# Stick-breaking attention (second layer): evacuation of the sample stream's new-key weights and transposed outputs moved from the Vector engine to the Scalar engine

A Trainium2 kernel in raw Bass, reviewed for correctness before it was run.

## The reference

~~~python
import math
import jax, jax.numpy as jnp
from jax import lax
import numpy as np
D_MODEL = 1024
BATCH = 1
SEQ = 512
DEPTH = 2
DEC_BATCH = 8
DEC_SEQ = 16
PAST_LEN = 1024
CHUNK = 64
Q_BLOCK = 128
N_A_LAYERS = max(1, DEPTH // 2)
N_B_LAYERS = DEPTH - N_A_LAYERS
DH_A = 64
H_A = D_MODEL // (2 * DH_A)
DV_A = 2 * DH_A
H_B = 16
DH_B = D_MODEL // H_B
D_FF = ((8 * D_MODEL + 3 * 256 - 1) // (3 * 256)) * 256
ROPE_THETA = 10000.0
EPS = 1e-6
kernel_name = 'yoco_diffattn_stickbreaking_stream_step'
def rms_norm(x, g):
    xf = x.astype(jnp.float32)
    y = xf * lax.rsqrt(jnp.mean(xf * xf, axis=-1, keepdims=True) + EPS)
    return (y * g.astype(jnp.float32)).astype(x.dtype)
def rope(x, pos):
    half = DH_A // 2
    inv = ROPE_THETA ** (-jnp.arange(half, dtype=jnp.float32) / half)
    ang = pos.astype(jnp.float32)[:, None] * inv[None, :]
    cos = jnp.cos(ang)[None, :, None, None, :]
    sin = jnp.sin(ang)[None, :, None, None, :]
    xf = x.astype(jnp.float32)
    x1, x2 = xf[..., :half], xf[..., half:]
    out = jnp.concatenate([x1 * cos - x2 * sin, x2 * cos + x1 * sin], axis=-1)
    return out.astype(x.dtype)
def diff_attention(q, k, v, lam, q_pos0):
    Tq, Tk = q.shape[1], k.shape[1]
    scale = DH_A ** -0.5
    outs = []
    for start in range(0, Tq, Q_BLOCK):
        stop = min(start + Q_BLOCK, Tq)
        last = q_pos0 + stop - 1
        k_end = min(Tk, (last // CHUNK + 1) * CHUNK)
        qb, kb, vb = q[:, start:stop], k[:, :k_end], v[:, :k_end]
        s = jnp.einsum('bqhcd,bkhcd->bhcqk', qb, kb).astype(jnp.float32) * scale
        q_chunk = (q_pos0 + jnp.arange(start, stop)) // CHUNK
        k_chunk = jnp.arange(k_end) // CHUNK
        mask = k_chunk[None, :] <= q_chunk[:, None]
        p = jax.nn.softmax(jnp.where(mask, s, -jnp.inf), axis=-1)
        w = p[:, :, 0] - lam * p[:, :, 1]
        outs.append(jnp.einsum('bhqk,bkhd->bqhd', w.astype(v.dtype), vb))
    return jnp.concatenate(outs, axis=1)
def stick_breaking_attention(q, k, v, q_pos0):
    Tq, Tk = q.shape[1], k.shape[1]
    scale = DH_B ** -0.5
    outs = []
    for start in range(0, Tq, Q_BLOCK):
        stop = min(start + Q_BLOCK, Tq)
        k_end = max(1, min(Tk, q_pos0 + stop - 1))
        qb, kb, vb = q[:, start:stop], k[:, :k_end], v[:, :k_end]
        z = jnp.einsum('bqhd,bkhd->bhqk', qb, kb).astype(jnp.float32) * scale
        q_pos = q_pos0 + jnp.arange(start, stop)
        mask = jnp.arange(k_end)[None, :] < q_pos[:, None]
        log_1m = jnp.where(mask, jax.nn.log_sigmoid(-z), 0.0)
        suffix = lax.cumsum(log_1m, axis=3, reverse=True) - log_1m
        a = jnp.where(mask, jnp.exp(jax.nn.log_sigmoid(z) + suffix), 0.0)
        outs.append(jnp.einsum('bhqk,bkhd->bqhd', a.astype(v.dtype), vb))
    return jnp.concatenate(outs, axis=1)
def swiglu(h, w_gate_up, w_down):
    gu = h @ w_gate_up
    g, u = gu[..., :D_FF], gu[..., D_FF:]
    return (jax.nn.silu(g) * u) @ w_down
def diff_attn_layer(h, past_k, past_v, pos0, w_qkv, g_q, g_k, lam_p, g_sub, w_o, lam_init):
    B, T, _ = h.shape
    nqk = H_A * 2 * DH_A
    qkv = h @ w_qkv
    q = qkv[..., :nqk].reshape(B, T, H_A, 2, DH_A)
    k = qkv[..., nqk:2 * nqk].reshape(B, T, H_A, 2, DH_A)
    v = qkv[..., 2 * nqk:].reshape(B, T, H_A, DV_A)
    pos = pos0 + jnp.arange(T, dtype=jnp.int32)
    q = rope(rms_norm(q, g_q), pos)
    k = rope(rms_norm(k, g_k), pos)
    k_all = k if past_k is None else jnp.concatenate([past_k, k], axis=1)
    v_all = v if past_v is None else jnp.concatenate([past_v, v], axis=1)
    lp = lam_p.astype(jnp.float32)
    lam = jnp.exp(jnp.sum(lp[0] * lp[1])) - jnp.exp(jnp.sum(lp[2] * lp[3])) + lam_init
    o = diff_attention(q, k_all, v_all, lam, pos0)
    o = rms_norm(o, g_sub) * (1.0 - lam_init)
    return o.reshape(B, T, H_A * DV_A) @ w_o, k, v
def shared_kv(x, kv_norm_g, w_kv_s):
    B, T, _ = x.shape
    kv = rms_norm(x, kv_norm_g) @ w_kv_s
    k = kv[..., :H_B * DH_B].reshape(B, T, H_B, DH_B)
    v = kv[..., H_B * DH_B:].reshape(B, T, H_B, DH_B)
    return k, v
def stick_breaking_layer(h, k_all, v_all, pos0, w_q, w_o):
    B, T, _ = h.shape
    q = (h @ w_q).reshape(B, T, H_B, DH_B)
    o = stick_breaking_attention(q, k_all, v_all, pos0)
    return o.reshape(B, T, H_B * DH_B) @ w_o
def trunk(x, past_k_a, past_v_a, past_k_s, past_v_s, pos0,
          norm_mix_g, norm_ffn_g, w_qkv_a, q_norm_g_a, k_norm_g_a, lambda_a, subln_g_a, w_o_a,
          kv_norm_g, w_kv_s, w_q_b, w_o_b, w_gate_up, w_down):
    new_k_a, new_v_a = [], []
    k_s_new = v_s_new = k_s_all = v_s_all = None
    for i in range(DEPTH):
        h = rms_norm(x, norm_mix_g[i])
        if i < N_A_LAYERS:
            pk = None if past_k_a is None else past_k_a[i]
            pv = None if past_v_a is None else past_v_a[i]
            lam_init = 0.8 - 0.6 * math.exp(-0.3 * i)
            mix, nk, nv = diff_attn_layer(h, pk, pv, pos0, w_qkv_a[i], q_norm_g_a[i], k_norm_g_a[i],
                                          lambda_a[i], subln_g_a[i], w_o_a[i], lam_init)
            new_k_a.append(nk)
            new_v_a.append(nv)
        else:
            if i == N_A_LAYERS:
                k_s_new, v_s_new = shared_kv(x, kv_norm_g, w_kv_s)
                if past_k_s is None:
                    k_s_all, v_s_all = k_s_new, v_s_new
                else:
                    k_s_all = jnp.concatenate([past_k_s, k_s_new], axis=1)
                    v_s_all = jnp.concatenate([past_v_s, v_s_new], axis=1)
            j = i - N_A_LAYERS
            mix = stick_breaking_layer(h, k_s_all, v_s_all, pos0, w_q_b[j], w_o_b[j])
        x = x + mix
        x = x + swiglu(rms_norm(x, norm_ffn_g[i]), w_gate_up[i], w_down[i])
    return x, jnp.stack(new_k_a), jnp.stack(new_v_a), k_s_new, v_s_new
def setup_inputs(seed: int = 0) -> dict:
    key = jax.random.key(seed)
    ks = jax.random.split(key, 20)
    def nrm(k, shape, scale=1.0):
        return jax.random.normal(k, shape, jnp.float32) * scale
    qkv_cols = 2 * H_A * 2 * DH_A + H_A * DV_A
    return {
        'x_prompt': nrm(ks[0], (BATCH, SEQ, D_MODEL)),
        'x_sample': nrm(ks[1], (DEC_BATCH, DEC_SEQ, D_MODEL)),
        'cache_k_a': nrm(ks[2], (N_A_LAYERS, DEC_BATCH, PAST_LEN, H_A, 2, DH_A)),
        'cache_v_a': nrm(ks[3], (N_A_LAYERS, DEC_BATCH, PAST_LEN, H_A, DV_A)),
        'cache_k_s': nrm(ks[4], (DEC_BATCH, PAST_LEN, H_B, DH_B)),
        'cache_v_s': nrm(ks[5], (DEC_BATCH, PAST_LEN, H_B, DH_B)),
        'norm_mix_g': 1.0 + nrm(ks[6], (DEPTH, D_MODEL), 0.02),
        'norm_ffn_g': 1.0 + nrm(ks[7], (DEPTH, D_MODEL), 0.02),
        'w_qkv_a': nrm(ks[8], (N_A_LAYERS, D_MODEL, qkv_cols), D_MODEL ** -0.5),
        'q_norm_g_a': 1.0 + nrm(ks[9], (N_A_LAYERS, DH_A), 0.02),
        'k_norm_g_a': 1.0 + nrm(ks[10], (N_A_LAYERS, DH_A), 0.02),
        'lambda_a': nrm(ks[11], (N_A_LAYERS, 4, DH_A), 0.1),
        'subln_g_a': 1.0 + nrm(ks[12], (N_A_LAYERS, DV_A), 0.02),
        'w_o_a': nrm(ks[13], (N_A_LAYERS, H_A * DV_A, D_MODEL), (H_A * DV_A) ** -0.5),
        'kv_norm_g': 1.0 + nrm(ks[14], (D_MODEL,), 0.02),
        'w_kv_s': nrm(ks[15], (D_MODEL, 2 * H_B * DH_B), D_MODEL ** -0.5),
        'w_q_b': nrm(ks[16], (N_B_LAYERS, D_MODEL, H_B * DH_B), D_MODEL ** -0.5),
        'w_o_b': nrm(ks[17], (N_B_LAYERS, H_B * DH_B, D_MODEL), (H_B * DH_B) ** -0.5),
        'w_gate_up': nrm(ks[18], (DEPTH, D_MODEL, 2 * D_FF), D_MODEL ** -0.5),
        'w_down': nrm(ks[19], (DEPTH, D_FF, D_MODEL), D_FF ** -0.5),
    }
def reference(x_prompt, x_sample, cache_k_a, cache_v_a, cache_k_s, cache_v_s,
              norm_mix_g, norm_ffn_g, w_qkv_a, q_norm_g_a, k_norm_g_a, lambda_a, subln_g_a, w_o_a,
              kv_norm_g, w_kv_s, w_q_b, w_o_b, w_gate_up, w_down):
    weights = (norm_mix_g, norm_ffn_g, w_qkv_a, q_norm_g_a, k_norm_g_a, lambda_a, subln_g_a, w_o_a,
               kv_norm_g, w_kv_s, w_q_b, w_o_b, w_gate_up, w_down)
    y_prompt, k_a_prompt, v_a_prompt, k_s_prompt, v_s_prompt = trunk(
        x_prompt, None, None, None, None, 0, *weights)
    past_len = cache_k_s.shape[1]
    y_sample, k_a_sample, v_a_sample, k_s_sample, v_s_sample = trunk(
        x_sample, cache_k_a, cache_v_a, cache_k_s, cache_v_s, past_len, *weights)
    return (y_prompt, y_sample, k_a_prompt, v_a_prompt, k_s_prompt, v_s_prompt,
            k_a_sample, v_a_sample, k_s_sample, v_s_sample)
_drawn_inputs = setup_inputs
def setup_inputs(seed=0):
    import zlib
    import numpy as np
    out = dict(_drawn_inputs(seed))
    spreads = {}
    factors = {'norm_ffn_g': 3.348,
     'q_norm_g_a': 3.154,
     'subln_g_a': 4.008,
     'kv_norm_g': 8.28,
     'cache_k_s': 4.686}
    for name, (base, spread) in spreads.items():
        noise = np.random.default_rng([zlib.crc32(name.encode()), seed]).standard_normal(out[name].shape)
        drawn = base * np.exp(spread * noise) if base else spread * noise
        out[name] = __import__('jax').numpy.asarray(drawn.astype(out[name].dtype))
    for name, factor in factors.items():
        out[name] = (out[name] * factor).astype(out[name].dtype)
    return out
~~~

## The kernel before

This version passed the check below.

Parts that the change does not touch are left out, as marked.

~~~python
from contextlib import ExitStack
import numpy as np
import concourse.bass as bass
from concourse import mybir
F32 = mybir.dt.float32
F32R = mybir.dt.float32r
BF16 = mybir.dt.bfloat16
ALU = mybir.AluOpType
ACT = mybir.ActivationFunctionType
AX = mybir.AxisListType
P = 128
D = 1024
KT = D // P
SEQ, DEC_B, DEC_T, PAST = 512, 8, 16, 1024
TOK = SEQ + DEC_B * DEC_T
TT = TOK // P
HALF = TOK // 2
DH = 64
D_FF = ((8 * D + 3 * 256 - 1) // (3 * 256)) * 256
UC = 256
QB = SEQ // P
G = 2
KEYS = PAST + DEC_T
N_PAIRS = DEC_B * G
EPS = 1e-6
LAM_INIT = 0.2
SCALE = DH ** -0.5
NEG = -2.0 ** 100
CHUNKS = [8, 8, 6]
assert sum(CHUNKS) * P == D_FF
H = P // 2
M_QA, M_Q0, M_Q1, M_KA, M_KB, M_S, M_N = np.cumsum([0, P, P, P, H, H, DEC_T]).tolist()
C_ID, C_SEL, C_A, C_B, C_B0, C_COS, C_SIN, C_N = np.cumsum([0, P, 64, 1, 1, DEC_B, TT * 32, TT * 32]).tolist()
S_G, S_SUB, S_QK, S_LAM, S_N = np.cumsum([0, 5 * KT, 1, 2 * DH, 4 * DH]).tolist()
# ... lines 35 to 42 left out
def program(nc, a_x, a_w, a_ka, a_va, a_ks, a_vs, a_masks, a_const, a_small, o_y, o_ka, o_va, o_ks, o_vs):
    with ExitStack() as ctx:
        def sem(name):
            return ctx.enter_context(nc.semaphore(name))
        def sb(stack, name, shape, dt=F32):
            return stack.enter_context(nc.sbuf_tensor(name, shape, dt))
# ... lines 49 to 136 left out
        ps = ctx.enter_context(nc.psum_tensor("ps", [P, 8, 512], F32))
# ... lines 138 to 159 left out
        UNITS = u0
# ... lines 161 to 208 left out
        class Norm:
# ... lines 210 to 218 left out
            def hi(self, act, t, x_ready):
                act.wait_ge(*x_ready)
                nc.scalar.activation(h_hi[:, t, :], xT[:, t, :], ACT.Copy, scale=self.g(t)).then_inc(norm["hi"], 1)
            def lo(self, dve, t):
                dve.wait_ge(norm["hi"], self.n * KT + t + 1)
# ... lines 224 to 250 left out
            def root(self, act, bank):
                if self.cols:
# ... lines 253 to 255 left out
                    act.wait_ge(norm["cols"], 2 * self.col_n + 1)
                    nc.scalar.activation(rstd_col, rstd_col, ACT.Exp, scale=-0.5).then_inc(norm["cols"], 1)
                if self.rows:
                    act.wait_ge(norm["ms"], self.row_n + 1)
                    nc.scalar.activation(rstd_row.rearrange("p (h n) -> p h n", h=2), ps[:, bank:bank + 2, 0:HALF],
                                         ACT.Ln, bias=eps, scale=1.0 / D).then_inc(norm["ln"], 1)
                    act.wait_ge(norm["ln"], self.row_n + 1)
                    nc.scalar.activation(rstd_row, rstd_row, ACT.Exp, scale=-0.5).then_inc(norm["rstd"], 1)
        mix = sems("mix", "f d s hi lo sq sum")
        class PairNorm(Norm):
# ... lines 266 to 271 left out
            def split(self, i, p):
                group = {0: 1, 4: 2, 3: 3, 6: 3, 1: 4, 2: 4, 5: 4}[i]
                return mix["lo"], (self.i * 4 + p) * 4 + group
            def pair_act(self, act, p, between=None):
                m, e, o = self.i * 4 + p, xT[:, 2 * p, :], xT[:, 2 * p + 1, :]
                ge, go = self.g(2 * p), self.g(2 * p + 1)
                act.wait_ge(*self.x(p, 0))
                nc.scalar.activation(ha_hi[:, p, :], e[:, 0:HALF], ACT.Copy, scale=ge).then_inc(mix["hi"], 1)
                if m > 0:
                    act.wait_ge(mix["lo"], 4 * m)
                nc.scalar.activation(f11[:, :], e[:, 0:HALF], ACT.Copy, scale=ge).then_inc(mix["f"], 1)
                act.wait_ge(mix["d"], m + 1)
                nc.scalar.activation(hd_hi[:, p, :], fd[:, :], ACT.Copy, scale=ge).then_inc(mix["hi"], 1)
                self.square(act, 2 * p)
                act.wait_ge(*self.x(p, 1))
                nc.scalar.activation(f22[:, :], o[:, HALF:TOK], ACT.Copy, scale=go).then_inc(mix["f"], 1)
                nc.scalar.activation(ho_hi[:, p, :], o, ACT.Copy, scale=go).then_inc(mix["hi"], 1)
                if between is not None:
                    between()
                act.wait_ge(mix["s"], 3 * m + 3)
                nc.scalar.activation(hs_hi[:, :, p, :], fs[:, :, :], ACT.Copy).then_inc(mix["hi"], 1)
                if p < 3:
                    self.square(act, 2 * p + 1)
# ... lines 295 to 343 left out
        def first_unit(pe, h_ready):
            for i in range(KT // 2):
                pe.wait_ge(*((piece["lo"], i + 1) if i < 3 else (lo_done, 1)))
                pe.wait_ge(h_ready[0], i + 1)
                for t in range(TT):
                    last = token_product(t, 0, i)
                    if i == KT // 2 - 1:
                        last.then_inc(mm, 1)
        def token_unit(pe, ph, j, ev, free=None, k_done=None, between=None):
            pe.wait_ge(lo_done, split_count(ph, j))
            for t in range(TT):
# ... lines 355 to 363 left out
                if between is not None:
                    between(t)
        def token_evac(act, ph, m, dst, ev):
            for t in range(TT):
                act.wait_ge(mm, tiles_before(ph, 2 * m + 1) + (t + 1))
                nc.scalar.activation(dst(t), ps[:, t, :], ACT.Copy, scale=rstd_col[:, t:t + 1]).then_inc(ev, 1)
        def quarter(n):
            return work[:, 2 * n:2 * n + 2, :].rearrange("p a n -> p (a n)")\
# ... lines 372 to 374 left out
        NH = TT * UC // DH
# ... lines 376 to 392 left out
        def qk_root(act, j):
            act.wait_ge(qk["ms"], j + 1)
            nc.scalar.activation(rstd, sumsq, ACT.Ln, bias=eps, scale=1.0 / DH).then_inc(qk["ln"], 1)
            act.wait_ge(qk["ln"], j + 1)
            nc.scalar.activation(rstd, rstd, ACT.Exp, scale=-0.5).then_inc(qk["rstd"], 1)
        def qk_tevac(act, j):
            act.wait_ge(qk["tr"], j + 1)
# ... lines 400 to 540 left out
        N_F = sum(CHUNKS)
# ... lines 542 to 564 left out
        def gu_hi_block(act, g, j, i):
# ... lines 566 to 572 left out
            else:
                act.wait_ge(mm, tiles_before(unit_before(g), 3 if i < 4 else 4))
            nc.scalar.activation(s_hi[i][:, :, :], factor(j % 2, i), ACT.Copy).then_inc(hi_done, 1)
        def gu_lo_block(dve, g, j, i):
            dve.wait_ge(hi_done, split_count(g, j, i))
# ... lines 578 to 656 left out
        def copy_p1(act, v, s):
            act.wait_ge(prod, 7 * v + 1)
            if v > 1:
                act.wait_ge(ff["c21"], v - 1)
            nc.scalar.activation(p1[:, s, :], ps[:, 3 * s, 0:HALF], ACT.Copy).then_inc(ff["p1"], 1)
        def ffn_act(act, f, nm, hook):
            def copy_p5(v, s):
                act.wait_ge(prod, 7 * v + 3)
                if v > 1:
                    act.wait_ge(ff["c22"], v - 1)
                nc.scalar.activation(p5[:, s, :], ps[:, 3 * s + 2, 0:HALF], ACT.Copy).then_inc(ff["p5"], 1)
            def silu(v, s):
                act.wait_ge(ff["g0"], v + 1)
                act.wait_ge(ff["g1"], v + 1)
                nc.scalar.activation(sg[:, s, :], sg[:, s, :], ACT.Silu).then_inc(ff["silu"], 1)
            def split_gu(v, j):
                act.wait_ge(ff["gu"], v + 1)
                nc.scalar.activation(gu_hi[:, j, :], up[:, j % 2, :], ACT.Copy).then_inc(ff["hi"], 1)
            for c, n, g, d, v in chunks(f):
                gu_hi_block(act, g, 0, 4)
# ... lines 677 to 866 left out
        RING_A = "x0 x1 extra work0 work1 raw1 w_hi0 w_lo0 w_hi1 w_lo1".split()
        RING_B = "x0 x1 extra raw1 w_hi0 w_lo0 work0 work1 w_hi1 w_lo1".split()
# ... lines 869 to 875 left out
        STEPS = KT * QB
        B_N, B_O, B_SUB, B_PT, B_PS, B_PV = 2, 3, 3, (4, 3), 5, 7
        OT_C, WN_C = 2 * P, 3 * P
        landing = sems("ring", "r0 r1 r2 r3 r4 r5 r6 r7 r8 r9 nz")
        class Attention:
# ... lines 881 to 906 left out
            @staticmethod
            def wait(eng, which, value):
                if value > 0:
                    eng.wait_ge(which, value)
            def loads(self, sp_, part, free):
                s = self.s
                for o in cache_order[part]:
# ... lines 914 to 921 left out
                    src = self.ka[2 * n + h, :, :] if kind == "k" else self.va[n, :, h * 2048:(h + 1) * 2048]
                    sp_.dma_start(dst, src).then_inc(landed, 16)
            def pool(self, pool, begin):
                for w in begin:
# ... lines 926 to 944 left out
            def pe_ps(self, k):
                pe, s = nc.tensor, self.s
                t, i = divmod(k, QB)
                n = (i + 1) * P
                self.wait(pe, s["pz" if self.b else "px"], k)
                for c in range(2):
                    d = slice(c * DH, (c + 1) * DH)
# ... lines 952 to 960 left out
            def pe_pt(self, k, r):
# ... lines 962 to 965 left out
                if self.pt_bank(k, r) == B_O:
                    self.wait(pe, s["oev"], (k + 1) // 2)
                for e, (c, j) in enumerate(self.blocks(k, r)):
                    src = (pp if self.b else pw)[:, k % 2, c, j * P:(j + 1) * P]
                    last = nc.tensor.transpose(ps[:, self.pt_bank(k, r), e * P:(e + 1) * P], src, ident)
                last.then_inc(s["pt"], 1)
            def pe_pv(self, k):
# ... lines 973 to 975 left out
                if i == 0:
                    self.wait(pe, s["po"], t)
                q = slice(i * P, (i + 1) * P)
                m = P // self.maps
# ... lines 980 to 986 left out
            def pe_s(self, n, part=range(2)):
# ... lines 988 to 990 left out
                if 0 in part:
                    pe.wait_ge(s["q"], self.queries(n))
                    self.wait(pe, s["x"], n)
                if self.b and n == 0:
                    pe.wait_ge(kq["qev"], KT - 1)
                for h in part:
                    self.wait(pe, s[("wev", "wne")[h]], n)
                    kh, landed = self.piece("k", n, h)
                    kh = kh.rearrange("p (t c) -> p t c", t=4)
# ... lines 1000 to 1006 left out
                if self.b and n == 0:
                    pe.wait_ge(kq["qev"], KT)
                self.wait(pe, s["wn"], n)
                self.wait(pe, s["o"], n - 1)
                for t in range(4):
                    out = ps[self.rows(t), B_N, 0:DEC_T]
# ... lines 1013 to 1025 left out
            def pe_wn(self, n):
# ... lines 1027 to 1030 left out
                first = PAST - n // G * DEC_T
                nc.tensor.transpose(ps[:, B_N, WN_C:WN_C + P], sp[:, g, first:first + P], ident).then_inc(s["w0"], 1)
            def pe_w2(self, n):
                pe, s, g = nc.tensor, self.s, n % G
# ... lines 1035 to 1038 left out
            def pe_v(self, n, part=range(2)):
# ... lines 1040 to 1058 left out
                if 1 not in part:
                    return
                pe.wait_ge(s["wn"], n + 1)
                for t in range(4):
                    last = nc.tensor.matmul(ps[self.rows(t), B_O, 0:P], swn[:, g, self.rows(t)],
# ... lines 1064 to 1066 left out
            def pe_o(self, n):
                s, g = self.s, n % G
                nc.tensor.wait_ge(s["oev"], n + 1)
                if n + 1 == N_PAIRS:
                    nc.tensor.wait_ge(s["wn"], N_PAIRS)
                    nc.tensor.wait_ge(s["o"], n)
                if self.b:
                    last = nc.tensor.transpose(ps[:, B_N, OT_C:OT_C + P], osb[:, g, :], ident)
                else:
                    last = nc.tensor.matmul(ps[:, B_N, OT_C:OT_C + 64], osb[:, g, :], sel[:, :], start=True, stop=True,
                                            skip_group_check=True)
                last.then_inc(s["otr"], 1)
            def pe_a(self, pe):
                self.pe_ps(0)
# ... lines 1081 to 1141 left out
            def act_pu(self, k):
                act, s, n = nc.scalar, self.s, (k % QB + 1) * P
                act.wait_ge(s["ps"], k + 1)
                self.wait(act, s["pw"], k - 1)
                nc.scalar.activation(self.odds(k, n), ps[:, B_PS:B_PS + 2, 0:n], ACT.Sigmoid, scale=-1.0)\
                    .then_inc(s["pu"], 1)
            def act_px(self, k):
                act, s, p, n = nc.scalar, self.s, k % 2, (k % QB + 1) * P
                if self.b:
                    act.wait_ge(s["ps"], k + 1)
                    z = ps[:, B_PS:B_PS + 2, 0:n]
                    self.wait(act, s["pt"], self.rounds(k - 1))
                    nc.scalar.activation(pp[:, p, :, 0:n], z, ACT.Sigmoid).then_inc(s["pz"], 1)
                else:
                    act.wait_ge(s["pm"], k + 1)
                    self.wait(act, s["pw"], k - 1)
                    for c in range(2):
                        last = nc.scalar.activation(pp[:, p, c, 0:n], ps[:, B_PS + c, 0:n], ACT.Exp,
# ... lines 1160 to 1164 left out
            def act_pt(self, k, r):
                act, s = nc.scalar, self.s
                act.wait_ge(s["pt"], self.rounds(k) + r + 1)
                if r == 0:
                    self.wait(act, s["pv"], k - 1)
                n = len(self.blocks(k, r))
                nc.scalar.activation(wt[:, k % 2, 4 * r:4 * r + n, :].rearrange("p b q -> p (b q)"),
                                     ps[:, self.pt_bank(k, r), 0:n * P], ACT.Copy).then_inc(s["pe"], 1)
            def dve_pt(self, k):
                s = self.s
                nc.vector.wait_ge(s["pt"], self.rounds(k) + 1)
                self.wait(nc.vector, s["pv"], k - 1)
                n = len(self.blocks(k, 0))
                nc.vector.tensor_copy(wt[:, k % 2, 0:n, :].rearrange("p b q -> p (b q)"),
                                      ps[:, self.pt_bank(k, 0), 0:n * P]).then_inc(s["pd"], 1)
            def act_po(self, t):
                act, s = nc.scalar, self.s
                act.wait_ge(s["pv"], QB * (t + 1))
                nc.scalar.activation(qkp[:, t, :], ps[:, B_PV, :], ACT.Copy).then_inc(s["po"], 1)
            def act_sx(self, n):
                act, s, g = nc.scalar, self.s, n % G
                if self.b:
                    act.wait_ge(s["s"], n + 1)
                    self.wait(act, s["p"], n)
                    nc.scalar.activation(sw[:, 0:KEYS], self.z, ACT.Sigmoid, scale=-1.0).then_inc(s["u"], 1)
                    self.wait(act, s["w2"], n - 1)
                    nc.scalar.activation(sp[:, g, 0:KEYS], self.z, ACT.Sigmoid).then_inc(s["x"], 1)
                else:
                    act.wait_ge(s["nm"], n + 1)
                    nc.scalar.activation(sp[:, g, 0:KEYS], self.z, ACT.Exp, bias=st[:, 16 + g:17 + g], scale=-1.0,
                                         accum_out=st[:, 18 + g:19 + g]).then_inc(s["x"], 1)
            def act_w1(self, n):
                s = self.s
                nc.scalar.wait_ge(s["w1"], n + 1)
                nc.scalar.activation(swt[n % G][:, 0:4, :].rearrange("p k c -> p (k c)"), ps[:, 0, :], ACT.Copy)\
                    .then_inc(s["wev"], 1)
            def act_w2(self, n):
                s = self.s
                nc.scalar.wait_ge(s["w2"], n + 1)
                nc.scalar.activation(swt[n % G][:, 4:8, :].rearrange("p k c -> p (k c)"), ps[:, 1, :], ACT.Copy)\
                    .then_inc(s["wne"], 1)
            def act_osb(self, n):
                act, s, g = nc.scalar, self.s, n % G
                act.wait_ge(s["pvs"], n + 1)
                if self.b:
                    last = nc.scalar.activation(osb[:, g, :], ps[:, B_O, 0:P], ACT.Copy)
                else:
                    act.wait_ge(s["rl"], n + 1)
                    last = nc.scalar.activation(osb[:, g, :], ps[:, B_O, 0:P], ACT.Copy, scale=st[:, 20 + g:21 + g])
                last.then_inc(s["oev"], 1)
            def act_hi(self, t):
                if t < KT - 1 or self.b:
                    nc.scalar.wait_ge(*((self.s["po"], t + 1) if self.b else (self.s["y"], t + 1)))
                nc.scalar.activation(o_hi[:, t, 0:SEQ], qkp[:, t, :], ACT.Copy).then_inc(self.s["hi"], 1)
            def act_his(self, g):
                t = slice(4 * g, 4 * g + 4)
                nc.scalar.activation(o_hi[:, t, SEQ:TOK], qks[:, t, :], ACT.Copy).then_inc(self.s["his"], 1)
            def act_a(self, act, begin, first, stored):
                for w in begin:
                    act.wait_ge(*w)
                self.act_px(0)
                self.act_sx(0)
                for n in range(N_PAIRS):
                    k = 2 * n
                    if n > 0:
                        self.act_osb(n - 1)
                        self.act_pt(k - 1, 0)
                    if n % 2 == 1:
                        self.act_pt(k, 0)
# ... lines 1234 to 1261 left out
                self.sub_ln(7)
                self.sub_sq(9)
                self.act_hi(6)
                self.sub_ln(8)
                act.wait_ge(self.s["y"], 8)
                self.act_his(0)
                act.wait_ge(self.s["y"], 9)
                self.act_hi(7)
                self.sub_ln(9)
                act.wait_ge(self.s["y"], 10)
                self.act_his(1)
            def act_b(self, act, first, stored):
                self.act_pu(0)
                self.act_px(0)
                self.act_sx(0)
                for n in range(N_PAIRS):
                    k = 2 * n
                    rounds = self.slot_rounds(n)
                    if n == N_PAIRS - 5:
                        for w in stored:
                            act.wait_ge(*w)
                    self.act_pu(k + 1)
                    self.act_px(k + 1)
                    if n % 2 == 0:
                        self.act_pt(*rounds[0])
                    self.act_w1(n)
                    self.act_w2(n)
                    for j, r in rounds[1:2]:
                        self.act_pt(j, r)
                    for j, r in rounds[2:]:
                        self.act_pt(j, r)
                    if k + 2 < STEPS:
                        self.act_pu(k + 2)
                        self.act_px(k + 2)
                    if n >= N_PAIRS - 5:
                        self.act_hi(n - (N_PAIRS - 5))
                    if n + 1 < N_PAIRS:
                        self.act_sx(n + 1)
                    else:
                        act.wait_ge(*self.last_used("w_hi0"))
                        split_hi(act, first, 0, 0)
                    if n + 1 < N_PAIRS:
                        self.act_osb(n)
                    if n % 2 == 0 and n > 0:
                        self.act_po(n // 2 - 1)
                self.act_osb(N_PAIRS - 1)
                for r in range(2):
                    self.act_pt(STEPS - 1, r)
                self.act_po(KT - 1)
                self.act_hi(5)
                act.wait_ge(self.s["o"], N_PAIRS)
                for g in range(G):
                    self.act_his(g)
                for t in range(6, KT):
                    self.act_hi(t)
            def dve_pm(self, ch, k):
                s, p, n = self.s, k % 2, (k % QB + 1) * P
                nc.vector.wait_ge(s["ps"], k + 1)
                self.wait(nc.vector, s["px"], k - 1)
                nc.vector.tensor_reduce(st[:, 8 + 2 * p:10 + 2 * p], ps[:, B_PS:B_PS + 2, 0:n], AX.X, ALU.min)\
                    .then_inc(s["pm"], 1)
            def dve_comb(self, ch, k):
                s, p, n = self.s, k % 2, (k % QB + 1) * P
                nc.vector.wait_ge(s["px"], k + 1)
                self.wait(nc.vector, s["pt"], k - 1)
                l, r = st[:, 12 + 2 * p:14 + 2 * p], st[:, 56 + 2 * p:58 + 2 * p]
                w = pw[:, p, 0, 0:n]
                ch.link(nc.vector.reciprocal(r, l))
                ch.link(nc.vector.tensor_scalar(w, pp[:, p, 1, 0:n], r[:, 1:2], neg_lam, ALU.mult, ALU.mult))
                nc.vector.scalar_tensor_tensor(w, pp[:, p, 0, 0:n], r[:, 0:1], w, ALU.mult, ALU.add)\
                    .then_inc(s["pw"], 1)
            def dve_prod(self, ch, k, between=None):
                s, p, n = self.s, k % 2, (k % QB + 1) * P
                nc.vector.wait_ge(s["pu"], k + 1)
                for c in range(2):
                    y = self.odds(k, n)[:, c, ::-1]
                    last = nc.vector.tensor_tensor_scan(y, y, y, 1.0, ALU.mult, ALU.min)
                ch.link(last)
                if between is not None:
                    between()
                nc.vector.wait_ge(s["pz"], k + 1)
                x = pp[:, p, :, 0:n]
                nc.vector.tensor_tensor(x, x, pw[:, p, :, SEQ - n + 1:SEQ + 1], ALU.mult).then_inc(s["pw"], 1)
            def queries(self, n):
                return n // G + (2 if self.b and n > 0 else 1)
            def dve_q(self, b, tiles=slice(0, KT)):
                s = self.s
                self.wait(nc.vector, s["s"], 2 * b - 2)
                new = slice(b * DEC_T, (b + 1) * DEC_T)
                for c in range(2):
                    rows_ = slice(c * DH, (c + 1) * DH)
                    last = nc.vector.tensor_scalar(qs[rows_, b % 2, tiles, c * DEC_T:(c + 1) * DEC_T],
                                                   qks[rows_, tiles, new], 1.0, None, ALU.mult)
                last.then_inc(s["q"], 1)
            def dve_sm(self, n):
                s, g = self.s, n % G
                nc.vector.wait_ge(s["s"], n + 1)
                nc.vector.tensor_reduce(st[:, 16 + g:17 + g], self.z, AX.X, ALU.min).then_inc(s["nm"], 1)
            def dve_rl(self, n):
                s, g = self.s, n % G
                nc.vector.wait_ge(s["x"], n + 1)
                self.wait(nc.vector, s["oev"], n - 1)
                nc.vector.reciprocal(st[:, 20 + g:21 + g], st[:, 18 + g:19 + g]).then_inc(s["rl"], 1)
            def dve_sprod(self, ch, n):
                s, g = self.s, n % G
                nc.vector.wait_ge(s["u"], n + 1)
                x = sw[:, 0:KEYS][:, ::-1]
                ch.link(nc.vector.tensor_tensor_scan(x, x, x, 1.0, ALU.mult, ALU.min))
                nc.vector.wait_ge(s["x"], n + 1)
                nc.vector.tensor_tensor(sp[:, g, 0:KEYS], sp[:, g, 0:KEYS], sw[:, 1:KEYS + 1], ALU.mult).then_inc(s["p"], 1)
            def dve_wn(self, n):
                s, g = self.s, n % G
                nc.vector.wait_ge(s["w0"], n + 1)
                self.wait(nc.vector, s["otr"], n)
                own = const[:, C_B0 + n // G:C_B0 + n // G + 1]
                nc.vector.tensor_scalar(swn[:, g, :], ps[:, B_N, WN_C:WN_C + P], own, None, ALU.mult).then_inc(s["wn"], 1)
            def dve_w2(self, n):
                s = self.s
                nc.vector.wait_ge(s["w2"], n + 1)
                nc.vector.tensor_copy(swt[n % G][:, 4:8, :].rearrange("p k c -> p (k c)"), ps[:, 1, :])\
                    .then_inc(s["wne"], 1)
            def dve_o(self, n):
                b, g = divmod(n, G)
                nc.vector.wait_ge(self.s["otr"], n + 1)
                dst = qks[:, 4 * g:4 * g + 4, b * DEC_T:(b + 1) * DEC_T]
                if self.b:
                    o = ps[:, B_N, OT_C:OT_C + P].rearrange("p (t c q) -> p t c q", t=4, c=2)
                    nc.vector.tensor_scalar(dst[0:DH], o[0:DH, :, 0, :], 1.0, None, ALU.mult)
                    last = nc.vector.tensor_scalar(dst[DH:P], o[DH:P, :, 1, :], 1.0, None, ALU.mult)
                else:
                    o = ps[:, B_N, OT_C:OT_C + 64].rearrange("p (t q) -> p t q", t=4)
                    last = nc.vector.tensor_scalar(dst, o, 1.0, None, ALU.mult)
                last.then_inc(self.s["o"], 1)
            def dve_lo(self, t):
                nc.vector.wait_ge(self.s["hi"], t + 1)
                nc.vector.tensor_tensor(o_lo[:, t, 0:SEQ], qkp[:, t, :], o_hi[:, t, 0:SEQ].bitcast(F32),
                                        ALU.subtract).then_inc(self.s["lo"], 1)
            def dve_los(self, g):
                t = slice(4 * g, 4 * g + 4)
                nc.vector.wait_ge(self.s["his"], g + 1)
                nc.vector.tensor_tensor(o_lo[:, t, SEQ:TOK], qks[:, t, :], o_hi[:, t, SEQ:TOK].bitcast(F32),
                                        ALU.subtract).then_inc(self.s["los"], 1)
            def prompt_ready(self, k):
                return self.s["lo"], k + 1
            def sample_ready(self, k):
                return self.s["los"], 1 if k < KT // 2 else 2
            def dve_a(self, dve, ch, begin, first, stored):
                s = self.s
                for w in begin:
                    dve.wait_ge(*w)
                ch.link(nc.vector.memset(qs[:, :, :, :], 0.0))
                self.dve_q(0)
                nc.vector.tensor_scalar(sel[:, :], const[:, C_SEL:C_SEL + 64], coef, None, ALU.mult)
                self.dve_pm(ch, 0)
                self.dve_comb(ch, 0)
                self.dve_sm(0)
                for n in range(N_PAIRS):
                    k = 2 * n
                    self.dve_pm(ch, k + 1)
                    self.dve_w2(n)
# ... lines 1422 to 1437 left out
                        self.sub_low(n // 2 - 1)
                    if n % 2 == 1 and n > 1:
                        self.sub_y((n - 3) // 2)
                dve.wait_ge(s["pv"], STEPS)
                for w in stored:
                    dve.wait_ge(*w)
                self.dve_lo(0)
                dve.wait_ge(*self.last_used("w_lo0"))
                split_lo(dve, first, 0, 0)
                self.dve_lo(1)
                self.dve_o(N_PAIRS - 1)
                for t in range(2, 5):
                    self.dve_lo(t)
                self.sub_y(7)
                self.dve_lo(5)
                self.sub_y(8)
                self.dve_lo(6)
                self.dve_los(0)
                self.dve_lo(7)
                self.sub_y(9)
                self.dve_los(1)
            def dve_b_begin(self, dve, ch):
                nc.vector.memset(pw[:, :, :, SEQ:SEQ + 4], 1.0)
                ch.link(nc.vector.memset(qs[:, :, :, :], 0.0))
                dve.wait_ge(kq["qev"], KT // 2)
                self.dve_q(0, slice(0, KT // 2))
                self.dve_prod(ch, 0)
            def dve_new(self, n):
                self.dve_wn(n)
                if n > 0:
                    self.dve_o(n - 1)
            def dve_b(self, dve, ch, first, stored):
                dve.wait_ge(kq["qev"], KT)
                nc.vector.memset(sw[:, KEYS:KEYS + 4], 1.0)
                self.dve_q(0, slice(KT // 2, KT))
                self.dve_sprod(ch, 0)
                for n in range(N_PAIRS):
                    k = 2 * n
                    if n % 2 == 1:
                        self.dve_pt(k - 1)
                    self.dve_prod(ch, k + 1, lambda: self.dve_new(n))
                    if n % 2 == 0 and n + 2 < N_PAIRS:
                        self.dve_q(n // 2 + 1)
                    if k + 2 < STEPS:
                        self.dve_prod(ch, k + 2)
                    if n + 1 < N_PAIRS:
                        self.dve_sprod(ch, n + 1)
                dve.wait_ge(*self.last_used("w_lo0"))
                split_lo(dve, first, 0, 0)
                dve.wait_ge(self.s["pv"], STEPS)
                for w in stored:
                    dve.wait_ge(*w)
                self.dve_lo(0)
                self.dve_lo(1)
                self.dve_o(N_PAIRS - 1)
                for t in range(2, 6):
                    self.dve_lo(t)
                for g in range(G):
                    self.dve_los(g)
                for t in range(6, KT):
                    self.dve_lo(t)
            def sub_x(self, r):
                if r in (7, 9):
                    g = (r - 7) // 2
                    return qks[:, 4 * g:4 * g + 4, :].rearrange("p t c -> p (t c)")
                return qkp[:, r if r < 7 else 7, :]
            @staticmethod
            def sub_buf(r):
                return pp[:, (r - 7) // 2, :, :] if r in (7, 9) else rows[:, :, 0:SEQ]
            def sub_ps(self, r):
                return ps[:, {7: 0, 8: 1}.get(r, B_SUB), :]
            def sub_sq(self, r):
                act, s = nc.scalar, self.s
                if r in (7, 9):
                    act.wait_ge(s["o"], 15 if r == 7 else N_PAIRS)
                else:
                    act.wait_ge(s["po"], r + 1 if r < 7 else KT)
                if r not in (7, 9):
                    self.wait(act, s["ms"], min(r, 7))
                nc.scalar.activation(self.sub_buf(r)[:, 0, :], self.sub_x(r), ACT.Square).then_inc(s["sq"], 1)
            def sub_high(self, r):
                act, s = nc.scalar, self.s
                act.wait_ge(s["sq"], r + 1)
                nc.scalar.activation(sub_hi[:, :], self.sub_buf(r)[:, 0, :], ACT.Copy).then_inc(s["sh"], 1)
            def sub_low(self, r):
                s = self.s
# ... lines 1524 to 1526 left out
            def sub_pe(self, r):
                pe, s = nc.tensor, self.s
                if r < 7:
                    pe.wait_ge(s["sl"], r + 1)
                    self.wait(pe, s["ln"], r)
                    nc.tensor.matmul(self.sub_ps(r), ones_r[:, :], sub_hi[:, :], start=True, stop=False)
                    nc.tensor.matmul(self.sub_ps(r), ones_r[:, :], sub_lo[:, :], start=False, stop=True)\
# ... lines 1534 to 1539 left out
            def sub_ln(self, r):
                act, s = nc.scalar, self.s
                act.wait_ge(s["ms"], r + 1)
                if r not in (7, 9):
                    self.wait(act, s["y"], min(r, 7))
                rms = self.sub_buf(r)[:, 1, :]
                nc.scalar.activation(rms, self.sub_ps(r), ACT.Ln, bias=eps, scale=1.0 / P).then_inc(s["ln"], 1)
                act.wait_ge(s["ln"], r + 1)
                nc.scalar.activation(rms, rms, ACT.Exp, scale=-0.5).then_inc(s["rstd"], 1)
            def sub_y(self, r):
                s, x = self.s, self.sub_x(r)
# ... lines 1551 to 1555 left out
        def kq_pe(pe, ph, ev, m_hi, m_lo, h_ready, ready=(), mid=None, ahead=None, frees0=((), ())):
            for j in range(4):
# ... lines 1558 to 1561 left out
                feature_unit(pe, ph, j, j % 2, m_hi, m_lo, KT, (0, 2), frees, ready if first else (),
                             h_ready=h_ready if first else None, mid=mid if first else None)
        def kq_dve(dve, ph, ev, tile0, scale, last, ahead=None, rooted=None):
            row = rstd_row.rearrange("p (a c) -> p a c", a=1)
            for j in range(4):
# ... lines 1567 to 1587 left out
        def _(sp_):
# ... lines 1589 to 1611 left out
            load(1, 1)
            sp_.dma_start(const[:, :], a_const).then_inc(loaded["const"], 16)
            sp_.dma_start(v5[:, 0, 0:M_N], a_masks).then_inc(loaded["masks"], 16)
            u_a, u_b = units["oa"][0], units["ob"][0]
# ... lines 1616 to 1656 left out
        def _(pool):
# ... lines 1658 to 1670 left out
            nc.gpsimd.dma_start(o_ks[:, :, 0:SEQ], qkp[:, KT:2 * KT, :]).then_inc(kq["stored"], 16)
            nc.gpsimd.dma_start(o_ks[:, :, SEQ:TOK], qks[:, KT:2 * KT, :]).then_inc(kq["stored"], 16)
            pool.wait_ge(kq["vev"], 2 * TT)
            nc.gpsimd.dma_start(o_vs.rearrange("(t p) c -> p t c", p=P), v5[:, :, :]).then_inc(kq["stored"], 16)
# ... lines 1675 to 1677 left out
        def _(act):
# ... lines 1679 to 1694 left out
            nc.scalar.activation(ones_r[:, :], ones[:, :], ACT.Copy)
            nc.scalar.activation(new_mask[:, :], v5[:, 0, M_S:M_N], ACT.Copy).then_inc(setup["const"], 1)
            split_hi(act, "qkv", 2, 0)
            first.root(act, 5)
# ... lines 1699 to 1743 left out
        def _(dve):
# ... lines 1745 to 1763 left out
            nc.vector.tensor_reduce(st[:, 4:6], tmp, AX.X, ALU.add).then_inc(setup["lam"], 1)
            dve.wait_ge(loaded["const"], 16)
            dve.wait_ge(setup["small"], 1)
            cos = const[:, C_COS:C_SIN].rearrange("p (t d) -> p t d", t=TT)
# ... lines 1768 to 1807 left out
        def _(pe):
            first_unit(pe, norms["mix0"].ready)
            token_unit(pe, "qkv", 1, qk["ev"], between=lambda t: norms["mix0"].pe(pe, 5) if t == 1 else None)
            pe.wait_ge(loaded["const"], 16)
            for j in range(2, 12):
                token_unit(pe, "qkv", j, qk["ev"])
# ... lines 1814 to 1816 left out
            pe.wait_ge(qk["ev"], 6 * TT)
            pe.wait_ge(setup["const"], 1)
            ta.pe_a(pe)
            output_pe(pe, "oa", 0, ta.prompt_ready, ta.sample_ready, lambda: ta.sub_pe(9))
            ffn_pe(pe, 0, X_OA, norms["ffn0"])
            kq_pe(pe, "ks", kq["kev"], h_hi, h_lo, norms["kv"].ready, mid=lambda: norms["kv"].pe(pe, 4))
            for j in range(4):
                token_unit(pe, "vs", j, kq["vev"], k_done=mix1["free"] if j == 3 else None,
                           free=lambda t: pe.wait_ge(kq["kev"], KT - (t < 2)))
            kq_pe(pe, "qb", kq["qev"], h2_hi, h_lo, (mix1["lo"], 0),
                  frees0=[[(kq["vev"], TT + 2)], [(kq["vev"], TT + 4)]],
# ... lines 1828 to 1865 left out
def kernel(x_prompt, x_sample, cache_k_a, cache_v_a, cache_k_s, cache_v_s, norm_mix_g, norm_ffn_g, w_qkv_a,
# ... lines 1867 to 1901 left out
    args = [nc.dram_tensor(n, a.shape, mybir.dt.from_np(a.dtype), kind="ExternalInput").ap()
            for n, a in ins.items()]
    args += [nc.dram_tensor(f"out_{n}", s, F32, kind="ExternalOutput").ap() for n, s in outs.items()]
# ... lines 1905 to 1915 left out
~~~

## The change

In the stick-breaking layer, the Vector engine carries the scans and products, and it also evacuated the own-key weight transpose (`swn`) and the transposed output (`qks`) from PSUM bank `B_N`. The change gives both jobs to the Scalar engine as `act_wn` and `act_o`, issued right after `act_w2(n)`, so that `dve_prod` runs without an interruption between its scan and its product. The masking by `own` becomes the scale operand of a Copy, and the two half-partition copies become two Copy activations. The last output evacuation moves to the end of `act_b`, in place of the wait on the Vector engine's count.

~~~diff
--- before.py
+++ after.py
@@ -1202,8 +1202,21 @@
                 s = self.s
                 nc.scalar.wait_ge(s["w2"], n + 1)
                 nc.scalar.activation(swt[n % G][:, 4:8, :].rearrange("p k c -> p (k c)"), ps[:, 1, :], ACT.Copy)\
                     .then_inc(s["wne"], 1)
+            def act_wn(self, n):
+                s, g = self.s, n % G
+                nc.scalar.wait_ge(s["w0"], n + 1)
+                self.wait(nc.scalar, s["otr"], n)
+                own = const[:, C_B0 + n // G:C_B0 + n // G + 1]
+                nc.scalar.activation(swn[:, g, :], ps[:, B_N, WN_C:WN_C + P], ACT.Copy, scale=own).then_inc(s["wn"], 1)
+            def act_o(self, n):
+                b, g = divmod(n, G)
+                nc.scalar.wait_ge(self.s["otr"], n + 1)
+                dst = qks[:, 4 * g:4 * g + 4, b * DEC_T:(b + 1) * DEC_T]
+                o = ps[:, B_N, OT_C:OT_C + P].rearrange("p (t c q) -> p t c q", t=4, c=2)
+                nc.scalar.activation(dst[0:DH], o[0:DH, :, 0, :], ACT.Copy)
+                nc.scalar.activation(dst[DH:P], o[DH:P, :, 1, :], ACT.Copy).then_inc(self.s["o"], 1)
             def act_osb(self, n):
                 act, s, g = nc.scalar, self.s, n % G
                 act.wait_ge(s["pvs"], n + 1)
                 if self.b:
@@ -1285,8 +1298,11 @@
                     if n % 2 == 0:
                         self.act_pt(*rounds[0])
                     self.act_w1(n)
                     self.act_w2(n)
+                    self.act_wn(n)
+                    if n > 0:
+                        self.act_o(n - 1)
                     for j, r in rounds[1:2]:
                         self.act_pt(j, r)
                     for j, r in rounds[2:]:
                         self.act_pt(j, r)
@@ -1308,9 +1324,9 @@
                 for r in range(2):
                     self.act_pt(STEPS - 1, r)
                 self.act_po(KT - 1)
                 self.act_hi(5)
-                act.wait_ge(self.s["o"], N_PAIRS)
+                self.act_o(N_PAIRS - 1)
                 for g in range(G):
                     self.act_his(g)
                 for t in range(6, KT):
                     self.act_hi(t)
@@ -1329,17 +1345,15 @@
                 ch.link(nc.vector.reciprocal(r, l))
                 ch.link(nc.vector.tensor_scalar(w, pp[:, p, 1, 0:n], r[:, 1:2], neg_lam, ALU.mult, ALU.mult))
                 nc.vector.scalar_tensor_tensor(w, pp[:, p, 0, 0:n], r[:, 0:1], w, ALU.mult, ALU.add)\
                     .then_inc(s["pw"], 1)
-            def dve_prod(self, ch, k, between=None):
+            def dve_prod(self, ch, k):
                 s, p, n = self.s, k % 2, (k % QB + 1) * P
                 nc.vector.wait_ge(s["pu"], k + 1)
                 for c in range(2):
                     y = self.odds(k, n)[:, c, ::-1]
                     last = nc.vector.tensor_tensor_scan(y, y, y, 1.0, ALU.mult, ALU.min)
                 ch.link(last)
-                if between is not None:
-                    between()
                 nc.vector.wait_ge(s["pz"], k + 1)
                 x = pp[:, p, :, 0:n]
                 nc.vector.tensor_tensor(x, x, pw[:, p, :, SEQ - n + 1:SEQ + 1], ALU.mult).then_inc(s["pw"], 1)
             def queries(self, n):
@@ -1383,16 +1397,10 @@
             def dve_o(self, n):
                 b, g = divmod(n, G)
                 nc.vector.wait_ge(self.s["otr"], n + 1)
                 dst = qks[:, 4 * g:4 * g + 4, b * DEC_T:(b + 1) * DEC_T]
-                if self.b:
-                    o = ps[:, B_N, OT_C:OT_C + P].rearrange("p (t c q) -> p t c q", t=4, c=2)
-                    nc.vector.tensor_scalar(dst[0:DH], o[0:DH, :, 0, :], 1.0, None, ALU.mult)
-                    last = nc.vector.tensor_scalar(dst[DH:P], o[DH:P, :, 1, :], 1.0, None, ALU.mult)
-                else:
-                    o = ps[:, B_N, OT_C:OT_C + 64].rearrange("p (t q) -> p t q", t=4)
-                    last = nc.vector.tensor_scalar(dst, o, 1.0, None, ALU.mult)
-                last.then_inc(self.s["o"], 1)
+                o = ps[:, B_N, OT_C:OT_C + 64].rearrange("p (t q) -> p t q", t=4)
+                nc.vector.tensor_scalar(dst, o, 1.0, None, ALU.mult).then_inc(self.s["o"], 1)
             def dve_lo(self, t):
                 nc.vector.wait_ge(self.s["hi"], t + 1)
                 nc.vector.tensor_tensor(o_lo[:, t, 0:SEQ], qkp[:, t, :], o_hi[:, t, 0:SEQ].bitcast(F32),
                                         ALU.subtract).then_inc(self.s["lo"], 1)
@@ -1461,12 +1469,8 @@
                 ch.link(nc.vector.memset(qs[:, :, :, :], 0.0))
                 dve.wait_ge(kq["qev"], KT // 2)
                 self.dve_q(0, slice(0, KT // 2))
                 self.dve_prod(ch, 0)
-            def dve_new(self, n):
-                self.dve_wn(n)
-                if n > 0:
-                    self.dve_o(n - 1)
             def dve_b(self, dve, ch, first, stored):
                 dve.wait_ge(kq["qev"], KT)
                 nc.vector.memset(sw[:, KEYS:KEYS + 4], 1.0)
                 self.dve_q(0, slice(KT // 2, KT))
@@ -1474,9 +1478,9 @@
                 for n in range(N_PAIRS):
                     k = 2 * n
                     if n % 2 == 1:
                         self.dve_pt(k - 1)
-                    self.dve_prod(ch, k + 1, lambda: self.dve_new(n))
+                    self.dve_prod(ch, k + 1)
                     if n % 2 == 0 and n + 2 < N_PAIRS:
                         self.dve_q(n // 2 + 1)
                     if k + 2 < STEPS:
                         self.dve_prod(ch, k + 2)
@@ -1488,9 +1492,8 @@
                 for w in stored:
                     dve.wait_ge(*w)
                 self.dve_lo(0)
                 self.dve_lo(1)
-                self.dve_o(N_PAIRS - 1)
                 for t in range(2, 6):
                     self.dve_lo(t)
                 for g in range(G):
                     self.dve_los(g)
~~~

## The check

The check is the build for the chip, then a run in the instruction-level simulator with its race detector on. The run must end, and the outputs must be finite and agree with the reference within bounds. The ways it can end:

A. it passes
B. a data race: two accesses to the same memory (SBUF, PSUM or DRAM) that nothing orders, a PSUM bank conflict among them
C. a semaphore race: a wait that different increments can meet, or an increment or clear that is not ordered with a wait and can change what the wait sees
D. deadlock or hang: instructions wait on each other for ever, whether the build finds the cycle, the simulator stops, or the run times out
E. NaN or inf turns up in an output or on the way
F. wrong values: finite, but they differ from the reference by more than the check allows
G. a read of memory that was never written or still holds another tile's data, or an access out of bounds
H. the build refuses the kernel: no space, an operand or instruction that the hardware rules do not allow, or a check of the builder such as low-precision accumulation
I. the chip stops the program with an error

## The review, before the run

**Order of `qks` at the end of `act_b` (least trusted).** The old tail was `act.wait_ge(self.s["o"], N_PAIRS)` followed by `act_his(0)` and `act_his(1)`. The wait is now replaced by `self.act_o(N_PAIRS - 1)`.

For n = 15, b = 7 and g = 1, so `act_o` writes `qks[:, 4:8, 112:128]` in two activations. `act_his(1)` then reads `qks[:, 4:8, :]`, which includes those columns. `act_his` has no wait, and after the change nothing in `act_b` waits for "o" to reach 16. Only `act_his(0)` lies between writer and reader.

Program order on one engine is not a completion fence. The Bass notes say same-engine waits are often required, and the Trainium skill's VectorE page reports stale same-engine reads, a ScalarE accumulator output among them. The kernel follows this rule on ScalarE itself:
- `root` waits on `norm["ln"]` between its Ln and its Exp.
- `sub_high` waits on "sq".
- `act_hi` in layer B waits on "po", which ScalarE itself increments.

This read-after-write therefore has no ordering edge.

`act_his(0)` is covered. It needs `act_o(14)`, and `pe_o(15)` waits for "o" ≥ 15 before the "otr" increment that `act_o(15)` waits for.

**Bank `B_N` after the loop.** The old `dve_o(15)` preceded `dve_lo(2)` on VectorE, so "lo" ≥ 3 implied that the bank had been read. Now "lo" values 3 to 6 imply only `act_hi` 2 to 5, all issued before `act_o(15)`. If `output_pe` writes bank 2 on those counts, that is a second unordered pair. Its banks are not shown.

**Bank `B_N` inside the loop: safe.** `act_wn(n)` keeps both old waits, "w0" ≥ n+1 and "otr" ≥ n. `pe_s(n+1)` waits "wn" ≥ n+1 and "o" ≥ n before it writes the bank. `pe_o(15)` waits "wn" ≥ 16 and "o" ≥ 15.

**`swn` reuse: safe.** "otr" ≥ n implies `pe_o(n-1)`, hence "oev" and "pvs" ≥ n, so `pe_v(n-2)` has finished with the slot.

**`qks` queries against outputs: safe.** `dve_q` reads on VectorE and `act_o` now writes on ScalarE. `pe_s` waits `queries(n)`: 1 for n = 0, 2 for n = 1, 3 for n = 2. `act_o(n)` follows that through "s", "pvs", "oev" and "otr".

**VectorE readers: safe.** `dve_los(g)` waits "his", which follows the ScalarE writes in that engine's completion order.

**Counts: safe.** "wn" gets 16 increments over n = 0..15. "o" gets 15 in the loop and one in the tail. Only the second activation of `act_o` increments, as before.

**Deadlock.** `act_wn(n)` needs `pe_o(n-1)`, which needs `act_osb(n-1)`, issued at the end of the previous trip. `act_sx(n+1)` needs "wn" ≥ n+1 and "o" ≥ n through `pe_s(n+1)`, and both are issued earlier in the trip. The danger is the evacuations `rounds[1:]`, now behind `act_wn` and `act_o`. If TensorE issued a `pe_pv`, or a `pe_v` into `B_O`, that needs one of these evacuations ahead of `pe_wn(n)` or `pe_o(n-1)`, the two engines would wait on each other. The TensorE loop is left out, but the old VectorE waits already place those transposes early, so this is unlikely.

**Operands and numerics: safe.** Copy with a [128,1] scale is already used in `token_evac`. `dst[0:DH]` and `o[0:DH, :, 0, :]` are both [64, 4, 16], and the second half starts at partition 64 on both sides. The mask multiply is unchanged. `const` reaches ScalarE ordered through TensorE's wait on `loaded["const"]`.

**`dve_prod`: safe.** `ch.link(last)` still stands between the scans and the product.

Chances: A 0.08, B 0.81, C 0.01, D 0.06, E 0.005, F 0.015, G 0.005, H 0.01, I 0.005.

Forecast: B

## The result

The version failed with a data race.

~~~text
RaceCondition: Single-core race (core 0)
READ(qks) without proper synchronization with prior op WRITE(qks) which is Activation instruction #894, but this READ is only synchronized with Activation instructions through #891.
Prior Instruction I-3063 : ACT Activation wait:S[tB_otr]>=16 out=[dt.float32@qks_set+624:[[2048, 64], [128, 4], [1, 16]]] in=[dt.float32@ps_set+1280:[[4096, 64], [32, 4], [1, 16]], 0, 1, 0] func=ActivationFunctionType.Copy 
Current Instruction I-3066 : ACT Activation out=[dt.float32r@o_hi_set+3072:[[5120, 128], [640, 4], [1, 128]]] in=[dt.float32@qks_set+512:[[2048, 128], [1, 512]], 0, 1, 0] func=ActivationFunctionType.Copy  update:S[tB_his]++1
~~~

## The repair

A later version passed the same check. Against the failing version:

~~~diff
--- before.py
+++ after.py
@@ -1320,18 +1320,19 @@
                         self.act_osb(n)
                     if n % 2 == 0 and n > 0:
                         self.act_po(n // 2 - 1)
                 self.act_osb(N_PAIRS - 1)
                 for r in range(2):
                     self.act_pt(STEPS - 1, r)
                 self.act_po(KT - 1)
                 self.act_hi(5)
                 self.act_o(N_PAIRS - 1)
+                act.wait_ge(self.s["o"], N_PAIRS)
                 for g in range(G):
                     self.act_his(g)
                 for t in range(6, KT):
                     self.act_hi(t)
             def dve_pm(self, ch, k):
                 s, p, n = self.s, k % 2, (k % QB + 1) * P
                 nc.vector.wait_ge(s["ps"], k + 1)
                 self.wait(nc.vector, s["px"], k - 1)
                 nc.vector.tensor_reduce(st[:, 8 + 2 * p:10 + 2 * p], ps[:, B_PS:B_PS + 2, 0:n], AX.X, ALU.min)\
~~~

## Why

**Fault.** The tail of `act_b` used to hold `act.wait_ge(self.s["o"], N_PAIRS)`, because VectorE wrote the last piece of `qks`. The change puts `self.act_o(N_PAIRS - 1)` in that place and drops the wait. Writer and reader are now both on ScalarE, and no semaphore stands between them.

**Decoding the message.** The prior instruction waits for `tB_otr` ≥ 16, which is `act_o(n)` with n + 1 = 16, so n = 15, b = 7, g = 1.
- It writes `qks_set+624`. Rows of `qks` hold 128 columns per tile, and 4·128 + 7·16 = 624.
- It covers 64 partitions and reads `ps_set+1280`, which is bank 2 (2·512 = 1024) plus `OT_C` (256), with c = 0.
- It is therefore the first activation of the pair, `dst[0:DH]`, the one without an increment.

The current instruction writes `o_hi_set+3072`, that is 4·640 + 512, and reads 512 elements from `qks_set+512`, that is tile 4 onward. This is `act_his(1)`.

Emission order accounts for the numbers between them. I-3063 is the first half of `act_o(15)`, the second half and `act_his(0)` follow, and I-3066 is `act_his(1)`. The read covers elements 512 to 1023 of the row, so it includes columns 112 to 127 of each of the four tiles, elements 624 to 639 in the first of them. None of the last three instructions carries a wait that depends on I-3063, so ScalarE has no proof that the write completed.

**Why synchronisation stops earlier.** The message says ScalarE is synchronised with its own work only through #891, while the write is #894. If each activation takes one number, #893 is `act_hi(5)`, #892 is `act_po(7)` and #891 is the last `act_pt`. That fits `act_po(7)` waiting for "pv" ≥ 32. The waits of `pe_pv` are left out, so this naming is an inference.

**Why `act_his(0)` was not named.** Tiles 0 to 3 are last written by `act_o(14)`. `act_o(15)` waits for "otr" ≥ 16. The increment that meets it comes from `pe_o(15)`, which first does `nc.tensor.wait_ge(s["o"], n)` with n = 15. The path through TensorE proves that `act_o(14)` completed.

**Repair.** One line, `act.wait_ge(self.s["o"], N_PAIRS)`, stands after `self.act_o(N_PAIRS - 1)`. "o" receives 15 increments in the loop (n = 1..15 call `act_o(n - 1)`) and one in the tail, so the wait for 16 can be met only once the second half of `act_o(15)` has completed. Only that second half increments. The passing run shows that the checker accepts it as covering the first half too, which fits an engine that runs its instructions in order. The wait is placed after the increment it needs, so ScalarE does not block itself. It is a cure, since the read now waits for the write to complete.

The rest of the change stays in the passing version: `act_wn`, the in-loop `act_o`, the simplified `dve_prod` and the VectorE removals. None of those lines is the cause.

**Not settled.** The failing run stopped at this pair, so it does not say whether another unordered pair existed in that version. The new wait also delays `act_his` and "los", and would order anything that depends on them. Whether that mattered elsewhere was not run.

## On a chip

The Trainium skill's VectorE page measures stale same-engine reads without a semaphore, one ScalarE case among them, so a missing order of this kind can be a real hazard and not only a rule of the checker. That ScalarE case is an accumulator output read as a scale operand, not a tensor input as here. The same page reports that one intervening VectorE instruction removed the effect, and here `act_his(0)` lies between the second write and the read. Whether this distance on ScalarE would give stale columns in `o_hi` on a chip is shown by nothing here.

## The review in hindsight

The review named the fault and the letter. The deciding step was to treat the replaced wait as an ordering edge and not as a formality: "`act_his` has no wait, and after the change nothing in `act_b` waits for "o" to reach 16." It also worked out the columns, `qks[:, 4:8, 112:128]`, and tested the claim that program order is enough against the kernel's own habit in `root`, `sub_high` and `act_hi`. It also cleared `act_his(0)` through `pe_o(15)`, which agrees with the tool naming only `act_his(1)`.

Its second suspicion was that `output_pe` might write bank 2 on "lo" counts 3 to 6. The repair adds no edge there, since `act_hi(2)` to `act_hi(5)` are issued before the new wait, and the repaired version passed. In that form the suspicion did not hold. The review put it as conditional on lines that are left out, so it is not a wrong step.

The doubt about `rounds[1:]` behind `act_wn` and `act_o` is also closed by the passing run, which keeps that order.

## What to carry to other kernels

When work moves to the engine that consumes its result, the old cross-engine wait does not become needless: unless another semaphore path or an explicit drain already proves the write complete, keep it, placed after the moved producer, and check which writes the increment it counts covers. Check each read that follows on that engine for a semaphore path back to the write, including paths through another engine; here tiles 0 to 3 had such a path and the last columns of tiles 4 to 7 did not. The last trip, moved out of the loop into the tail, needs its own check, because the waits that protect earlier trips may come from work that has no next trip.
